# Two transformer layers with sparse, differential, latent and neighbourhood attention

A Trainium2 kernel in Tile, and a series of changes to it. Each change is traced through the code, then its result is given.

The kernel keeps the residual stream feature-major in `XT` and holds each layer's activations as high and low `F32R` parts in `hH` and `hL`. `load_w` streams weight chunks by DMA through rotating `raw`, `wh` and `wl` slots, and TensorE forms three products per pair into PSUM tiles of the tags `acc` and `aux`. In the first layer the input projection runs in four groups of four feature tiles; in the last group `after_block` turns finished columns into attention heads, which are stored back into slots of `hH` and `hL` and multiplied by `w_o` before a gated feed-forward stage. The second layer runs latent attention and neighbourhood attention with meta tokens, then a second feed-forward stage that writes `out`. Tile derives all semaphores and slot releases from the recorded tile accesses, and the pools of each phase are closed with `ph.close()` before the next phase opens its own.

## The inputs

The reference program's inputs, by name, type and shape:

~~~text
x: float32 [1, 256, 2048]
c: float32 [1, 2048]
positions: int32 [1, 256]
w_ada: float32 [1, 2048, 12288]
b_ada: float32 [1, 12288]
g_attn_pre: float32 [1, 2048]
g_attn_post: float32 [1, 2048]
g_ffn_pre: float32 [1, 2048]
g_ffn_post: float32 [1, 2048]
w_in: float32 [1, 2048, 5456]
lambda_q1: float32 [1, 64]
lambda_k1: float32 [1, 64]
lambda_q2: float32 [1, 64]
lambda_k2: float32 [1, 64]
g_diff_sub: float32 [1, 128]
w_o: float32 [1, 2048, 2048]
w_gate: float32 [1, 2048, 5632]
w_up: float32 [1, 2048, 5632]
w_down: float32 [1, 5632, 2048]
meta_tokens_2: float32 [16, 2048]
mix_norm_g_2: float32 [1, 2048]
w_in_2: float32 [1, 2048, 3904]
na_q_g_2: float32 [1, 128]
na_k_g_2: float32 [1, 128]
na_rpb_2: float32 [1, 8, 15, 31]
na_meta_bias_2: float32 [1, 8, 16]
mla_cq_g_2: float32 [1, 512]
mla_ckv_g_2: float32 [1, 256]
w_q_up_2: float32 [1, 512, 1536]
w_kv_up_2: float32 [1, 256, 2048]
mla_q_g_2: float32 [1, 192]
mla_k_g_2: float32 [1, 192]
na_out_g_2: float32 [1, 1024]
mla_out_g_2: float32 [1, 1024]
w_out_2: float32 [1, 2048, 2048]
ffn_norm_g_2: float32 [1, 2048]
w_gate_2: float32 [1, 2048, 5632]
w_up_2: float32 [1, 2048, 5632]
conv_w_2: float32 [1, 3, 5632]
conv_b_2: float32 [1, 5632]
w_down_2: float32 [1, 5632, 2048]
~~~

## The kernel

This version passes the check below. Parts that the changes do not touch are left out, as marked.

~~~python
from contextlib import ExitStack
import concourse.bass as bass
import concourse.tile as tile
from concourse import mybir
from concourse._compat import with_exitstack
from concourse.masks import make_identity
F32 = mybir.dt.float32
F32R = mybir.dt.float32r
I32 = mybir.dt.int32
AF = mybir.ActivationFunctionType
ALU = mybir.AluOpType
AX = mybir.AxisListType
D = 2048
S = 256
KT = D // 128
NM = 16
LEN = NM + S
FF = 5632
FT = FF // 128
HALF = FT // 2
PROJ = 5456
EPS = 1e-6
NEG = -1e30
TAKEN = -3e38
TOPK = 64
_ROWS = [
# ... lines 27 to 32 left out
_ROW = {}
_NROW = 0
for _n, _c in _ROWS:
    _ROW[_n] = _NROW
    _NROW += _c
@with_exitstack
def kernel_body(
    ctx: ExitStack,
    tc: tile.TileContext,
# ... lines 42 to 46 left out
    w_in: bass.AP,
    w_o: bass.AP,
    w_gate: bass.AP,
    w_up: bass.AP,
# ... lines 51 to 62 left out
):
    nc = tc.nc
    CH = 1024
    AHEAD = 3000
    const = ctx.enter_context(tc.tile_pool(name="const", bufs=1))
    res = ctx.enter_context(tc.tile_pool(name="res", bufs=1))
    rawp = ctx.enter_context(tc.tile_pool(name="raw", bufs=4))
    whp = ctx.enter_context(tc.tile_pool(name="wh", bufs=3))
    wlp = ctx.enter_context(tc.tile_pool(name="wl", bufs=3))
    adap = ctx.enter_context(tc.tile_pool(name="ada", bufs=2))
    smallp = ctx.enter_context(tc.tile_pool(name="small", bufs=2))
    accp = ctx.enter_context(tc.tile_pool(name="accp", bufs=4, space=bass.MemoryType.PSUM))
    auxp = ctx.enter_context(tc.tile_pool(name="auxp", bufs=4, space=bass.MemoryType.PSUM))
    def acc_tile():
        return accp.tile([128, 512], F32, tag="acc", name="acc")
    def aux_tile():
        return auxp.tile([128, 512], F32, tag="aux", name="aux")
    ident = const.tile([128, 128], F32, name="ident")
    make_identity(nc, ident)
    ones = const.tile([128, 128], F32, name="ones")
    nc.vector.memset(ones, 1.0)
    halves = const.tile([128, 2, 128], F32, name="halves")
# ... lines 85 to 87 left out
    swap = const.tile([128, 128], F32, name="swap")
    for b in range(4):
        nc.vector.tensor_copy(swap[:, 32 * b:32 * b + 32], ident[:, 32 * (b ^ 1):32 * (b ^ 1) + 32])
    cst = const.tile([128, 760], F32, name="cst")
# ... lines 92 to 96 left out
    vec = const.tile([128, 512], F32, name="vec")
    def v(name, i=0, n=1):
        r = _ROW[name] + i
        return vec[:, r:r + n]
    XT = res.tile([128, KT, LEN], F32, name="XT")
    xreal = XT[:, :, NM:LEN]
    hH = res.tile([128, KT, LEN], F32R, name="hH")
    hL = res.tile([128, KT, LEN], F32R, name="hL")
    mod = res.tile([128, 6, KT], F32, name="mod")
    def rsqrt(src, scale, y, v_, t_, bias=EPS, add=None):
        if add is None:
            nc.vector.tensor_scalar(v_, src, scale, bias, ALU.mult, ALU.add)
        else:
            nc.vector.scalar_tensor_tensor(v_, src, scale, add, ALU.mult, ALU.add)
        nc.scalar.activation(y, v_, AF.Ln)
        nc.scalar.activation(y, y, AF.Exp, scale=-0.5)
        nc.vector.scalar_tensor_tensor(t_, y, -0.5, y, ALU.mult, ALU.mult)
        nc.vector.tensor_mul(t_, t_, v_)
        nc.vector.scalar_tensor_tensor(y, t_, 1.5, y, ALU.add, ALU.mult)
    def split(src, h, l):
        nc.scalar.copy(h, src)
        nc.vector.tensor_sub(l, src, h.bitcast(F32))
    count = [0]
    def load_w(srcs, nk, ncol):
        with tc.high_priority(offset=AHEAD):
            raw = rawp.tile([128, CH], F32, tag="raw", name="raw")
            rv = raw[:, :nk * ncol].rearrange("p (k c) -> p k c", k=nk)
            for dst, src in srcs(rv):
                nc.sync.dma_start(dst, src)
            wh = whp.tile([128, CH], F32R, tag="wh", name="wh")
            wl = wlp.tile([128, CH], F32R, tag="wl", name="wl")
# ... lines 128 to 133 left out
    def block_of(w, k0, nk, c0, ncol):
        return w[k0 * 128:(k0 + nk) * 128, c0:c0 + ncol].rearrange("(k p) c -> p k c", p=128)
    def mm3(ps, wh, wl, xh, xl, first, last):
        nc.tensor.matmul(ps, lhsT=wh, rhs=xh, start=first, stop=False)
        nc.tensor.matmul(ps, lhsT=wh, rhs=xl, start=False, stop=False)
        nc.tensor.matmul(ps, lhsT=wl, rhs=xh, start=False, stop=last)
    def wstat(pss, w, c0, ncol, kts, act, n, first=True, last=True, srcs=None):
        nf = ncol // 128
        kc = CH // ncol
        i = 0
        while i < len(kts):
            m = min(kc, len(kts) - i)
            k0 = kts[i]
            if srcs is None:
                def chunk(rv, k0=k0, m=m):
                    return [(rv, block_of(w, k0, m, c0, ncol))]
            else:
                def chunk(rv, k0=k0, m=m):
                    return srcs(rv, k0, m)
            wh, wl = load_w(chunk, m, ncol)
            for j in range(m):
                xh, xl = act(kts[i + j])
                for f in range(nf):
                    mm3(pss[f][:, 0:n], wh[:, j, f * 128:(f + 1) * 128], wl[:, j, f * 128:(f + 1) * 128],
                        xh, xl, first and i + j == 0, last and i + j == len(kts) - 1)
            i += m
    def ada(which, cb):
        acc = adap.tile([128, 512], F32, tag="adacc", name="adacc")
        with tc.high_priority(offset=AHEAD):
            kc = CH // 512
            for k0 in range(0, KT, kc):
                raw = rawp.tile([128, CH], F32, tag="raw", name="raw")
                rv = raw.rearrange("p (k c) -> p k c", k=kc)
                nc.sync.dma_start(rv, block_of(w_ada, k0, kc, which * D + cb * 512, 512))
                for j in range(kc):
                    if k0 + j == 0:
                        nc.vector.tensor_scalar(acc, rv[:, j, :], csil[:, 0:1], None, ALU.mult)
                    else:
                        nc.vector.scalar_tensor_tensor(acc, rv[:, j, :], csil[:, k0 + j:k0 + j + 1], acc,
                                                       ALU.mult, ALU.add)
        ps = aux_tile()
        for j in range(4):
            nc.tensor.matmul(ps[:, j:j + 1], lhsT=acc[:, j * 128:(j + 1) * 128], rhs=ones[:, 0:1],
                             start=True, stop=True)
        nc.vector.tensor_add(mod[:, which, 4 * cb:4 * cb + 4], ps[:, 0:4], v("b_ada", which * 16 + 4 * cb, 4))
    SHIFT_A, SCALE_A, GATE_A, SHIFT_F, SCALE_F, GATE_F = range(6)
    ph = ExitStack()
    projp = ph.enter_context(tc.tile_pool(name="proj", bufs=1))
    proj = projp.tile([128, 2, PROJ], F32, name="proj")
    cs = projp.tile([128, 2, 3, 24], F32, name="cs")
    cbias = projp.tile([128, 384], F32, name="cbias")
    lam = projp.tile([128, 1], F32, name="lam")
    gds = projp.tile([128, 1], F32, name="gds")
    csil = const.tile([128, KT], F32, name="csil")
    rx = projp.tile([128, S], F32, name="rx")
    with ExitStack() as st:
        stp = st.enter_context(tc.tile_pool(name="start", bufs=2))
        st1 = st.enter_context(tc.tile_pool(name="start1", bufs=1))
        for i in range(0, _NROW, 128):
            n = min(128, _NROW - i)
            pk = stp.tile([128, 128], F32, tag="pk", name="pk")
# ... lines 195 to 201 left out
        pos_i = st1.tile([128, 2], I32, name="pos_i")
        nc.sync.dma_start(pos_i, positions.rearrange("o (t p) -> p (o t)", p=128))
        xt = []
        for t in range(2):
            xs = st1.tile([128, D], F32, name=f"xs{t}")
            nc.sync.dma_start(xs, x[0, t * 128:(t + 1) * 128, :])
            xt.append(xs)
        ms = st1.tile([NM, D], F32, name="ms")
        nc.sync.dma_start(ms, meta)
        posf = st1.tile([128, 2], F32, name="posf")
        nc.vector.tensor_copy(posf, pos_i)
        ang = st1.tile([128, 2, 2, 24], F32, name="ang")
        kk = st1.tile([128, 2, 2, 24], F32, name="kk")
# ... lines 215 to 217 left out
        MAGIC = 12582912.0
# ... lines 219 to 233 left out
        lp = st1.tile([128, 2], F32, name="lp")
# ... lines 235 to 239 left out
        le = st1.tile([128, 2], F32, name="le")
# ... lines 241 to 255 left out
        for k in range(0, KT, 2):
            sq = stp.tile([128, 2, S], F32, tag="sq", name="sq")
# ... lines 258 to 260 left out
        va = stp.tile([128, S], F32, tag="va", name="va")
        ta = stp.tile([128, S], F32, tag="ta", name="ta")
        rsqrt(ps[:, 0:S], 1.0 / D, rx, va, ta)
    NB = 11
    blk = [(b * 512, min(512, PROJ - b * 512)) for b in range(NB)]
    GK = 4
    ORDER = [10, 9, 8, 6, 7, 0, 2, 4, 1, 3, 5]
    atp = ph.enter_context(tc.tile_pool(name="at", bufs=2))
    at1 = ph.enter_context(tc.tile_pool(name="at1", bufs=1))
    def modulated(src, r, kt, sc, sh):
        h32 = atp.tile([128, S], F32, tag="h32", name="h32")
        nc.vector.tensor_mul(h32, src, r)
        nc.vector.tensor_scalar(h32, h32, sc, sh, ALU.mult, ALU.add)
        split(h32, hH[:, kt, 0:S], hL[:, kt, 0:S])
    A1 = at1.tile([128, KT], F32, name="A1")
    def rope(t, c0, nh, dim):
# ... lines 277 to 282 left out
        ra = atp.tile([128, 128], F32, tag="ra", name="ra")
        rb = atp.tile([128, 128], F32, tag="rb", name="rb")
# ... lines 285 to 290 left out
    def to_features(dst, cols):
        for i in range(0, len(cols), 2):
            ps = aux_tile()
            m = min(2, len(cols) - i)
            for j in range(m):
                for t in range(2):
                    nc.tensor.transpose(ps[:, (2 * j + t) * 128:(2 * j + t + 1) * 128],
                                        proj[:, t, cols[i + j]:cols[i + j] + 128], ident)
            nc.scalar.copy(dst[:, i:i + m, :], ps[:, 0:m * 256].rearrange("p (a b) -> p a b", a=m))
    skT = at1.tile([128, 1, S], F32, name="skT")
    ikT = at1.tile([128, S], F32, name="ikT")
    score = at1.tile([128, 384], F32, name="score")
    bias = at1.tile([128, 384], F32, name="bias")
    iw = at1.tile([128, 2, 16], F32, name="iw")
    QR = [(0, 0, 128), (1, 128, 384)]
    def scores(qT, kT):
        ps = aux_tile()
        nc.tensor.matmul(ps[:, 0:128], lhsT=qT[:, 0:128], rhs=kT[:, 0:128], start=True, stop=True)
        nc.tensor.matmul(ps[:, 128:384], lhsT=qT[:, 128:256], rhs=kT[:, 0:256], start=True, stop=True)
        return ps
    seen = [0]
    def index_heads(c0, n, h0):
        iqT = atp.tile([128, 2, S], F32, tag="iqT", name="iqT")
        to_features(iqT, [c0 + 128 * i for i in range(n // 2)])
        for i in range(n // 2):
            for g in range(2):
                h = h0 + 2 * i + g
                ps = scores(iqT[64 * g:64 * g + 64, i, :], ikT[64 * g:64 * g + 64, :])
                rl = atp.tile([128, 384], F32, tag="rl", name="rl")
                nc.scalar.activation(rl, ps[:, 0:384], AF.Relu)
                for t, a, b in QR:
                    w = iw[:, t, h:h + 1]
                    if seen[0] == 0:
                        nc.vector.tensor_scalar(score[:, a:b], rl[:, a:b], w, None, ALU.mult)
                    else:
                        nc.vector.scalar_tensor_tensor(score[:, a:b], rl[:, a:b], w, score[:, a:b],
                                                       ALU.mult, ALU.add)
                seen[0] += 1
    def top_keys():
        nc.vector.tensor_add(score, score, cbias)
        for t, a, b in QR:
            m8 = atp.tile([128, 8], F32, tag="m8", name="m8")
            for _ in range(TOPK // 8):
                nc.vector.max(m8, score[:, a:b])
                nc.vector.match_replace(out=score[:, a:b], in_to_replace=m8, in_values=score[:, a:b], imm_value=TAKEN)
        nc.vector.tensor_scalar(bias, score, TAKEN, 1e30, ALU.is_equal, ALU.mult)
        nc.vector.scalar_tensor_tensor(bias, bias, NEG, cbias, ALU.add, ALU.add)
    def softmax(ps, scale, bias_):
        s = atp.tile([128, 384], F32, tag="s", name="s")
        nc.vector.scalar_tensor_tensor(s, ps[:, 0:384], scale, bias_, ALU.mult, ALU.add)
        mx = atp.tile([128, 2], F32, tag="mx", name="mx")
        sm = atp.tile([128, 2], F32, tag="sm", name="sm")
        e = atp.tile([128, 384], F32, tag="e", name="e")
        for t, a, b in QR:
            nc.vector.tensor_reduce(mx[:, t:t + 1], s[:, a:b], axis=AX.X, op=ALU.max, negate=True)
            nc.scalar.activation(e[:, a:b], s[:, a:b], AF.Exp, bias=mx[:, t:t + 1], accum_out=sm[:, t:t + 1])
        rs = atp.tile([128, 2], F32, tag="rs", name="rs")
        nc.vector.reciprocal(rs, sm)
        return e, rs
    def transposed(p):
        ps = aux_tile()
        nc.tensor.transpose(ps[:, 0:128], p[:, 0:128], ident)
        nc.tensor.transpose(ps[:, 128:256], p[:, 128:256], ident)
        nc.tensor.transpose(ps[:, 256:384], p[:, 256:384], ident)
        pT = atp.tile([128, 384], F32, tag="pT", name="pT")
        nc.scalar.copy(pT, ps[:, 0:384])
        return pT
    def dsa_pair(c0, h0):
        sqT = atp.tile([128, 2, S], F32, tag="sqT", name="sqT")
        to_features(sqT, [c0, c0 + 128])
        for i in range(2):
            e, rs = softmax(scores(sqT[:, i, :], skT[:, 0, :]), 128 ** -0.5, bias)
            for t, a, b in QR:
                nc.gpsimd.tensor_scalar(e[:, a:b], e[:, a:b], rs[:, t:t + 1], None, ALU.mult)
            pT = transposed(e)
            ps = aux_tile()
            nc.tensor.matmul(ps[:, 0:256], lhsT=proj[:, 0, 4224:4352], rhs=pT[:, 0:256], start=True, stop=False)
            nc.tensor.matmul(ps[:, 128:256], lhsT=proj[:, 1, 4224:4352], rhs=pT[:, 256:384], start=False, stop=True)
            split(ps[:, 0:256], hH[:, h0 + i, 0:S], hL[:, h0 + i, 0:S])
    def diff_pair(h0):
        qT = atp.tile([128, 2, S], F32, tag="dqT", name="dqT")
        kT = atp.tile([128, 2, S], F32, tag="dkT", name="dkT")
        to_features(qT, [128 * h0, 128 * h0 + 128])
        to_features(kT, [1024 + 128 * h0, 1024 + 128 * h0 + 128])
        for i in range(2):
# ... lines 376 to 386 left out
            ps = aux_tile()
            nc.tensor.matmul(ps[:, 0:128], lhsT=pT[:, 0:128], rhs=proj[:, 0, vc], start=True, stop=True)
            nc.tensor.matmul(ps[:, 128:256], lhsT=pT[:, 128:256], rhs=proj[:, 0, vc], start=True, stop=False)
            nc.tensor.matmul(ps[:, 128:256], lhsT=pT[:, 256:384], rhs=proj[:, 1, vc], start=False, stop=True)
            o = atp.tile([128, 256], F32, tag="o", name="o")
            oo = atp.tile([128, 128], F32, tag="oo", name="oo")
            ss = atp.tile([128, 2], F32, tag="ss", name="ss")
            va_ = atp.tile([128, 2], F32, tag="va2", name="va2")
            ta_ = atp.tile([128, 2], F32, tag="ta2", name="ta2")
            ro = atp.tile([128, 2], F32, tag="ro", name="ro")
# ... lines 397 to 402 left out
            ps = aux_tile()
            for t in range(2):
                nc.tensor.transpose(ps[:, t * 128:t * 128 + 128], o[:, t * 128:t * 128 + 128], ident)
            nc.scalar.activation(hH[:, 8 + h, 0:S], ps[:, 0:256], AF.Copy, scale=gds)
            nc.vector.scalar_tensor_tensor(hL[:, 8 + h, 0:S], ps[:, 0:256], gds, hH[:, 8 + h, 0:S].bitcast(F32),
                                           ALU.mult, ALU.subtract)
    def after_block(b):
        c0, n = blk[b]
        if b == 10:
            for t in range(2):
                nc.vector.tensor_scalar(iw[:, t, :], proj[:, t, 5440:5456], 16 ** -0.5 * 64 ** -0.5, None, ALU.mult)
                rope(t, 5376, 1, 64)
                rope(t, 5120, 4, 64)
            ik2 = at1.tile([128, 2, 128], F32, name="ik2")
            ps = aux_tile()
            for t in range(2):
                for g in range(2):
                    nc.vector.tensor_copy(ik2[:, t, 64 * g:64 * g + 64], proj[:, t, 5376:5440])
                nc.tensor.transpose(ps[:, t * 128:t * 128 + 128], ik2[:, t, :], ident)
            nc.scalar.copy(ikT, ps[:, 0:256])
            index_heads(5120, 4, 12)
        elif b == 9:
            for t in range(2):
                rope(t, 4608, 8, 64)
            index_heads(4608, 4, 4)
            index_heads(4864, 4, 8)
        elif b == 8:
            for t in range(2):
                rope(t, 4096, 1, 128)
                rope(t, 4352, 4, 64)
            to_features(skT, [4096])
            index_heads(4352, 4, 0)
            top_keys()
        elif b in (6, 7):
            for t in range(2):
                rope(t, c0, 4, 128)
            for i in range(2):
                dsa_pair(c0 + 256 * i, 4 * (b - 6) + 2 * i)
        elif b in (0, 1, 2, 3):
            for t in range(2):
                rope(t, c0, 8, 64)
        else:
            for i in range(2):
                diff_pair(4 * (b - 4) + 2 * i)
    for g in range(KT // GK):
# ... lines 448 to 456 left out
        for b in ORDER:
# ... lines 458 to 460 left out
            for k0 in range(g * GK, (g + 1) * GK, kc):
                wh, wl = load_w(lambda rv, k0=k0: [(rv, block_of(w_in, k0, kc, c0, n))], kc, n)
                for j in range(kc):
                    kt = k0 + j
                    for t in range(2):
                        ts_ = slice(t * 128, t * 128 + 128)
                        nc.tensor.matmul(ps[t][:, 0:n], lhsT=hH[:, kt, ts_], rhs=wh[:, j], start=kt == g * GK, stop=False)
                        nc.tensor.matmul(ps[t][:, 0:n], lhsT=hH[:, kt, ts_], rhs=wl[:, j], start=False, stop=False)
                        nc.tensor.matmul(ps[t][:, 0:n], lhsT=hL[:, kt, ts_], rhs=wh[:, j], start=False,
                                         stop=kt == g * GK + GK - 1)
            for t in range(2):
                if g == 0:
                    nc.scalar.copy(proj[:, t, c0:c0 + n], ps[t][:, 0:n])
                else:
                    nc.vector.tensor_add(proj[:, t, c0:c0 + n], proj[:, t, c0:c0 + n], ps[t][:, 0:n])
            if g == 3:
                after_block(b)
    for cb in range(4):
        ada(GATE_A, cb)
    for cb in range(4):
        ada(SHIFT_F, cb)
    ph.close()
    def hl(n, o=0):
        return lambda kt: (hH[:, kt, o:o + n], hL[:, kt, o:o + n])
    ph = ExitStack()
    mTp = ph.enter_context(tc.tile_pool(name="mT", bufs=1))
    mT = mTp.tile([128, KT, S], F32, name="mT")
    ssum = mTp.tile([128, S], F32, name="ssum")
    rpost = mTp.tile([128, S], F32, name="rpost")
    va = mTp.tile([128, S], F32, name="va")
    ta = mTp.tile([128, S], F32, name="ta")
    gp = mTp.tile([128, KT], F32, name="gp")
    Af = mTp.tile([128, KT], F32, name="Af")
    fp = ph.enter_context(tc.tile_pool(name="ff", bufs=3))
    actp = ph.enter_context(tc.tile_pool(name="act", bufs=1))
    aH = actp.tile([128, HALF, S], F32R, name="aH")
    aL = actp.tile([128, HALF, S], F32R, name="aL")
    def add_square(src, n, total, first):
        if first:
            nc.scalar.activation(total, src, AF.Square)
        else:
            sq = fp.tile([128, LEN], F32, tag="t", name="sq")
            nc.scalar.activation(sq[:, 0:n], src, AF.Square)
            nc.vector.tensor_add(total, total, sq[:, 0:n])
    def total_rsqrt(total, n, y, v_, t_, dim):
        ps = aux_tile()
        nc.tensor.matmul(ps[:, 0:n], lhsT=ones, rhs=total, start=True, stop=True)
        rsqrt(ps[:, 0:n], 1.0 / dim, y, v_, t_)
    nc.vector.tensor_mul(gp, mod[:, GATE_A, :], v("g_attn_post", 0, KT))
    DIFF, DSA = list(range(8)), list(range(8, 16))
    NG = KT // 2
    def mixed(kt):
        return hH[:, (kt + 8) % 16, 0:S], hL[:, (kt + 8) % 16, 0:S]
    def o_evac(pss, grp):
        for f in range(2):
            ft = 2 * grp + f
            nc.scalar.activation(mT[:, ft, :], pss[f][:, 0:S], AF.Copy, scale=gp[:, ft:ft + 1])
            add_square(pss[f][:, 0:S], S, ssum, ft == 0)
    pss2 = [[acc_tile(), acc_tile()] for _ in range(2)]
    for grp in range(2):
        wstat(pss2[grp], w_o, grp * 256, 256, DSA, mixed, S, True, False)
    for grp in range(2):
        wstat(pss2[grp], w_o, grp * 256, 256, DIFF, mixed, S, False, True)
        o_evac(pss2[grp], grp)
    for grp in range(2, NG):
        pss = [acc_tile(), acc_tile()]
        wstat(pss, w_o, grp * 256, 256, DSA + DIFF, mixed, S)
        o_evac(pss, grp)
        if grp in (3, 4, 5, 6):
            ada(SCALE_F, grp - 3)
    nc.vector.scalar_tensor_tensor(Af, mod[:, SCALE_F, :], 1.0, v("g_ffn_pre", 0, KT), ALU.add, ALU.mult)
    def post_norm(total, y):
        total_rsqrt(total, S, y, va, ta, D)
        for kt in range(KT):
            nc.vector.tensor_mul(mT[:, kt, :], mT[:, kt, :], y)
            nc.vector.tensor_add(xreal[:, kt, :], xreal[:, kt, :], mT[:, kt, :])
    post_norm(ssum, rpost)
    for kt in range(KT):
        add_square(xreal[:, kt, :], S, ssum, kt == 0)
    total_rsqrt(ssum, S, rpost, va, ta, D)
    for kt in range(KT):
        h32 = fp.tile([128, LEN], F32, tag="t", name="h32")
        nc.vector.tensor_mul(h32[:, 0:S], xreal[:, kt, :], rpost)
        nc.scalar.activation(hH[:, kt, 0:S], h32[:, 0:S], AF.Identity, scale=Af[:, kt:kt + 1],
                             bias=mod[:, SHIFT_F, kt:kt + 1])
        nc.vector.tensor_scalar(h32[:, 0:S], h32[:, 0:S], Af[:, kt:kt + 1], mod[:, SHIFT_F, kt:kt + 1],
                                ALU.mult, ALU.add)
        nc.vector.tensor_sub(hL[:, kt, 0:S], h32[:, 0:S], hH[:, kt, 0:S].bitcast(F32))
    ALLK = list(range(KT))
    for half in range(2):
        for grp in range(HALF // 2):
            c0 = (half * HALF + 2 * grp) * 128
            pg = [acc_tile(), acc_tile()]
            wstat(pg, w_gate, c0, 256, ALLK, hl(S), S)
            sg = fp.tile([128, 2, LEN], F32, tag="sg", name="sg")
            for f in range(2):
                nc.scalar.activation(sg[:, f, 0:S], pg[f][:, 0:S], AF.Silu)
            pu = [acc_tile(), acc_tile()]
            wstat(pu, w_up, c0, 256, ALLK, hl(S), S)
            for f in range(2):
                nc.vector.tensor_mul(sg[:, f, 0:S], sg[:, f, 0:S], pu[f][:, 0:S])
# ... lines 562 to 568 left out
        for grp in range(NG):
            pss = [acc_tile(), acc_tile()]
            wstat(pss, wd, grp * 256, 256, ks, lambda k: (aH[:, k, :], aL[:, k, :]), S)
            for f in range(2):
                ft = 2 * grp + f
                if half == 0:
                    nc.scalar.copy(mT[:, ft, :], pss[f][:, 0:S])
                else:
                    nc.vector.tensor_add(mT[:, ft, :], mT[:, ft, :], pss[f][:, 0:S])
                    add_square(mT[:, ft, :], S, ssum, ft == 0)
                    nc.gpsimd.tensor_scalar(mT[:, ft, :], mT[:, ft, :], gp[:, ft:ft + 1], None, ALU.mult)
    nc.scalar.preload_act_table_set("natural_log_exp_and_others")
    post_norm(ssum, rpost)
    ph.close()
    NQ = S + 2
    ph = ExitStack()
    b2 = ph.enter_context(tc.tile_pool(name="b2", bufs=1))
    mix = b2.tile([128, KT, NQ], F32, name="mix")
    rh = b2.tile([128, LEN], F32, name="rh")
    tot = b2.tile([128, LEN], F32, name="tot")
    va = b2.tile([128, LEN], F32, name="va2b")
    ta = b2.tile([128, LEN], F32, name="ta2b")
    latx = ExitStack()
    wk = latx.enter_context(tc.tile_pool(name="lat", bufs=1))
    fp = wk
    for kt in range(KT):
        add_square(XT[:, kt, :], LEN, tot, kt == 0)
        nc.scalar.activation(hH[:, kt, :], XT[:, kt, :], AF.Copy, scale=v("mix_norm_g_2", kt))
        nc.vector.scalar_tensor_tensor(hL[:, kt, :], XT[:, kt, :], v("mix_norm_g_2", kt), hH[:, kt, :].bitcast(F32),
                                       ALU.mult, ALU.subtract)
    total_rsqrt(tot, LEN, rh, va, ta, D)
    gcs = b2.tile([128, 4, LEN], F32, name="gcs")
    for i, (tb, g) in enumerate(((cos2, "q_rope"), (sin2, "q_swap"), (cos2, "k_rope"), (sin2, "k_swap"))):
        nc.gpsimd.tensor_scalar(gcs[:, i, :], tb, v(g), None, ALU.mult)
    mb = b2.tile([128, 8, NM], F32, name="mb")
    nc.sync.dma_start(mb, meta_bias.partition_broadcast(128))
    def latent(c0, nt, gname, dim, H, L):
        lat = wk.tile([128, 4, LEN], F32, tag="lat", name="lat")
        tl = wk.tile([128, LEN], F32, tag="tl", name="tl")
        for grp in range(nt // 2):
            pss = [acc_tile(), acc_tile()]
            wstat(pss, w_in2, c0 + grp * 256, 256, ALLK, hl(LEN), LEN)
            for f in range(2):
                i = 2 * grp + f
                nc.vector.tensor_mul(lat[:, i, :], pss[f][:, 0:LEN], rh)
                add_square(lat[:, i, :], LEN, tl, i == 0)
        rl_ = wk.tile([128, LEN], F32, tag="rl_", name="rl_")
        vl = wk.tile([128, LEN], F32, tag="vl", name="vl")
        tt = wk.tile([128, LEN], F32, tag="tt", name="tt")
# ... lines 618 to 621 left out
    cqH, cqL = (b2.tile([128, 4, LEN], F32R, name=n) for n in ("cqH", "cqL"))
    ckH, ckL = (b2.tile([128, 2, LEN], F32R, name=n) for n in ("ckH", "ckL"))
# ... lines 624 to 626 left out
    def kpe_src(rv, k0, m):
        blk_ = block_of(w_in2, k0, m, 3840, 64)
        return [(rv[:, :, 0:64], blk_), (rv[:, :, 64:128], blk_)]
    wstat(ps, w_in2, 3840, 128, ALLK, hl(LEN), LEN, srcs=kpe_src)
    latx.close()
    wk = ph.enter_context(tc.tile_pool(name="wk", bufs=2))
    wk1 = ph.enter_context(tc.tile_pool(name="wk1", bufs=1))
    t1 = ph.enter_context(tc.tile_pool(name="t1", bufs=8))
    fp = t1
    kpe = b2.tile([128, LEN], F32, name="kpe")
    kss = b2.tile([128, LEN], F32, name="kss")
    kr = b2.tile([128, LEN], F32, name="kr")
    sqk = t1.tile([128, LEN], F32, tag="t", name="sqk")
# ... lines 640 to 644 left out
    def roped(dst, src, i):
        ps = aux_tile()
        nc.tensor.matmul(ps[:, 0:LEN], lhsT=swap, rhs=src, start=True, stop=True)
        rt = t1.tile([128, LEN], F32, tag="t", name="rt")
        nc.vector.tensor_mul(rt, ps[:, 0:LEN], gcs[:, i + 1, :])
        nc.gpsimd.tensor_mul(dst, src, gcs[:, i, :])
        nc.vector.tensor_add(dst, dst, rt)
    roped(kr, kpe, 2)
    KB = [(0, NM), (NM, 128), (NM + 128, 128)]
    MIXS = [b2.tile([128, NQ], F32, name=f"mixs{i}") for i in range(2)]
    def attend(psq, scale, biasq, psm, biasm, mkeys, vt, f, pair):
        pT = wk.tile([128, 3, NQ], F32, tag="pT2", name="pT2")
        b1, b0 = aux_tile(), aux_tile()
        for t in range(2):
            mx = wk.tile([128, 1], F32, tag="mx", name="mx")
            sm = wk.tile([128, 1], F32, tag="sm", name="sm")
            rs = wk.tile([128, 1], F32, tag="rs", name="rs")
            e = t1.tile([128, LEN], F32, tag="t", name="e2")
            if biasq is None:
                nc.vector.tensor_reduce(mx, psq[t][:, 0:LEN], axis=AX.X, op=ALU.max, negate=True)
                nc.vector.tensor_scalar(mx, mx, scale, None, ALU.mult)
                nc.scalar.activation(e, psq[t][:, 0:LEN], AF.Exp, bias=mx, scale=scale, accum_out=sm)
            else:
                s = t1.tile([128, LEN], F32, tag="t", name="s2")
                nc.vector.scalar_tensor_tensor(s, psq[t][:, 0:LEN], scale, biasq[:, t, :], ALU.mult, ALU.add)
                nc.vector.tensor_reduce(mx, s, axis=AX.X, op=ALU.max, negate=True)
                nc.scalar.activation(e, s, AF.Exp, bias=mx, accum_out=sm)
            nc.vector.reciprocal(rs, sm)
            nc.gpsimd.tensor_scalar(e, e, rs, None, ALU.mult)
            nc.tensor.transpose(b0[0:NM, t * 128:t * 128 + 128], e[:, 0:NM], ident)
            for kb in (1, 2):
                c = (kb - 1) * 256 + t * 128
                nc.tensor.transpose(b1[:, c:c + 128], e[:, KB[kb][0]:KB[kb][0] + 128], ident)
        nc.scalar.copy(pT[:, 1:3, 2:NQ], b1.rearrange("p (a b) -> p a b", a=2))
        nc.scalar.copy(pT[0:NM, 0, 2:NQ], b0[0:NM, 0:256])
        return pT
    def meta_probs(ps, n, scale, biasm):
        mx = wk.tile([64, 1], F32, tag="mxm", name="mxm")
        sm = wk.tile([64, 1], F32, tag="smm", name="smm")
        e = t1.tile([64, LEN], F32, tag="t", name="em")
        s = t1.tile([64, LEN], F32, tag="t", name="sm2")
# ... lines 686 to 700 left out
    def head_out(pT, vt, ft, g, total, first, full):
        ps = aux_tile()
        nc.tensor.matmul(ps[:, 0:NQ], lhsT=vt[0:NM, 0, :], rhs=pT[0:NM, 0, :], start=True, stop=False)
        for kb in (1, 2):
            o = 0 if full else 2
            nc.tensor.matmul(ps[:, o:NQ], lhsT=vt[:, kb, :], rhs=pT[:, kb, o:NQ], start=False, stop=kb == 2)
        add_square(ps[:, 0:NQ], NQ, total, first)
        nc.scalar.activation(mix[:, ft, :], ps[:, 0:NQ], AF.Copy, scale=g)
    for hp in range(4):
        h0 = 2 * hp
        def q_src(rv, k0, m):
            return [(rv[:, :, i * 128:i * 128 + 128], block_of(w_q_up, k0, m, (h0 + i) * 192, 128)) for i in range(2)]
        def qr_src(rv, k0, m):
            return [(rv[:, :, i * 64:i * 64 + 64], block_of(w_q_up, k0, m, (h0 + i) * 192 + 128, 64)) for i in range(2)]
        def k_src(rv, k0, m):
            return [(rv[:, :, i * 128:i * 128 + 128], block_of(w_kv_up, k0, m, (h0 + i) * 256, 128)) for i in range(2)]
        def v_src(rv):
            return [(rv[:, :, i * 128:i * 128 + 128], block_of(w_kv_up, 0, 2, (h0 + i) * 256 + 128, 128))
                    for i in range(2)]
        cqs = lambda kt: (cqH[:, kt, :], cqL[:, kt, :])
        cks = lambda kt: (ckH[:, kt, :], ckL[:, kt, :])
        qn = wk.tile([128, 2, LEN], F32, tag="qn", name="qn")
        qr = t1.tile([128, LEN], F32, tag="t", name="qr")
        qrr = wk.tile([128, LEN], F32, tag="qrr", name="qrr")
        kn = wk.tile([128, 2, LEN], F32, tag="kn", name="kn")
        krr = wk.tile([128, LEN], F32, tag="krr", name="krr")
        sqs = wk1.tile([128, 2, LEN], F32, tag="sqs", name="sqs")
        sqr = t1.tile([128, LEN], F32, tag="t", name="sqr")
        rr = wk.tile([128, 4, LEN], F32, tag="rr", name="rr")
# ... lines 730 to 735 left out
        for i in range(2):
# ... lines 737 to 741 left out
            rsqrt(ps[:, 0:LEN], 1.0 / 192, rr[:, i, :], t1.tile([128, LEN], F32, tag="t", name="vr"), t1.tile([128, LEN], F32, tag="t", name="tr"))
        pss = [acc_tile(), acc_tile()]
        wstat(pss, None, 0, 256, [0, 1], cks, LEN, srcs=k_src)
        sqs = wk1.tile([128, 2, LEN], F32, tag="sqs", name="sqs")
        for i in range(2):
# ... lines 747 to 750 left out
            rsqrt(ps[:, 0:LEN], 1.0 / 192, rr[:, 2 + i, :], t1.tile([128, LEN], F32, tag="t", name="vr"),
                  t1.tile([128, LEN], F32, tag="t", name="tr"), add=kss)
# ... lines 753 to 759 left out
        vt = wk.tile([128, 3, 256], F32, tag="vt", name="vt")
# ... lines 761 to 770 left out
        for i in range(2):
            hs = slice(64 * i, 64 * i + 64)
            nc.tensor.matmul(psm[32 * i:32 * i + 32, 0:LEN], lhsT=qn[:, i, 0:32], rhs=kn[:, i, :], start=True, stop=False,
                             tile_position=(0, 32 * i))
            nc.tensor.matmul(psm[32 * i:32 * i + 32, 0:LEN], lhsT=qrr[hs, 0:32], rhs=krr[hs, :], start=False, stop=True,
                             tile_position=(64 * i, 32 * i))
        pm = meta_probs(psm, LEN, scale, None)
        pmT = wk1.tile([128, 3, 64], F32, tag="pmT", name="pmT")
        nc.scalar.copy(pmT[:, 1:3, :], pm[:, 64:192].rearrange("p (a b) -> p a b", a=2))
        nc.scalar.copy(pmT[0:NM, 0, :], pm[0:NM, 0:64])
        for i in range(2):
            hs = slice(64 * i, 64 * i + 64)
            psq = []
            for t in range(2):
                ps = aux_tile()
                qs = slice(NM + t * 128, NM + t * 128 + 128)
                nc.tensor.matmul(ps[:, 0:LEN], lhsT=qn[:, i, qs], rhs=kn[:, i, :], start=True, stop=False)
                nc.tensor.matmul(ps[:, 0:LEN], lhsT=qrr[hs, qs], rhs=krr[hs, :], start=False, stop=True)
                psq.append(ps)
            pT = attend(psq, scale, None, None, None, None, None, None, None)
            mc = slice(32 * i + 14, 32 * i + 16)
            nc.gpsimd.tensor_copy(pT[:, 1:3, 0:2], pmT[:, 1:3, mc])
# ... lines 793 to 796 left out
    for hp in range(4):
        h0 = 2 * hp
        qk = []
        for c0, g in ((0, "na_q_g_2"), (1024, "na_k_g_2")):
            pss = [acc_tile(), acc_tile()]
            wstat(pss, w_in2, c0 + h0 * 128, 256, ALLK, hl(LEN), LEN)
            q = wk.tile([128, 2, LEN], F32, tag="qn" if c0 == 0 else "kn", name="q2")
            sqs = wk1.tile([128, 2, LEN], F32, tag="sqs", name="sqs")
            rr = wk.tile([128, 2, LEN], F32, tag="rr2", name="rr2")
            for i in range(2):
# ... lines 807 to 810 left out
                rsqrt(ps[:, 0:LEN], 1.0 / 128, rr[:, i, :], t1.tile([128, LEN], F32, tag="t", name="vr"), t1.tile([128, LEN], F32, tag="t", name="tr"))
# ... lines 812 to 814 left out
        pss = [acc_tile(), acc_tile()]
        wstat(pss, w_in2, 2048 + h0 * 128, 256, ALLK, hl(LEN), LEN)
        vt = wk.tile([128, 3, 256], F32, tag="vt", name="vt")
        for i in range(2):
            vf = t1.tile([128, LEN], F32, tag="t", name="vf")
# ... lines 820 to 830 left out
        pmT = wk1.tile([128, 3, 64], F32, tag="pmT", name="pmT")
        nc.scalar.copy(pmT[0:NM, 0, :], pm[0:NM, 0:64])
        for i in range(2):
            nb = wk.tile([128, 2, LEN], F32, tag="nb", name="nb")
            nbr = wk1.tile([128, 2, S], F32, tag="nbr", name="nbr")
            for t in range(2):
                for r in range(2):
                    dr = 3 - (2 * t + r)
                    nc.sync.dma_start(nbr[64 * r:64 * r + 64, t, :].rearrange("p (a b) -> p a b", a=4),
                                      band[h0 + i, dr:dr + 4].rearrange("a q k -> q a k"))
                nc.gpsimd.tensor_add(nb[:, t, NM:LEN].rearrange("p (a b) -> p a b", a=4),
# ... lines 842 to 850 left out
            pT = attend(psq, na_scale, nb, None, None, None, None, None, None)
            nc.gpsimd.tensor_copy(pT[0:NM, 0, 0:2], pmT[0:NM, 0, 32 * i + 14:32 * i + 16])
            head_out(pT, vt[:, :, i * 128:i * 128 + 128], h0 + i, v("na_out_g_2", h0 + i), MIXS[0], h0 + i == 0, False)
    for part in (1, 0):
        rn = b2.tile([128, NQ], F32, name=f"rn{part}")
        total_rsqrt(MIXS[part], NQ, rn, va[:, 0:NQ], ta[:, 0:NQ], 1024)
        for ft in range(8 * part, 8 * part + 8):
            nc.vector.tensor_mul(mix[:, ft, :], mix[:, ft, :], rn)
            split(mix[:, ft, :], hH[:, ft, 0:NQ], hL[:, ft, 0:NQ])
    xq = XT[:, :, NM - 2:LEN]
    pss2 = [[acc_tile(), acc_tile()] for _ in range(2)]
    def out_evac(pss, grp):
        for f in range(2):
            ft = 2 * grp + f
            nc.vector.tensor_add(xq[:, ft, :], xq[:, ft, :], pss[f][:, 0:NQ])
            add_square(xq[:, ft, :], NQ, tot[:, 0:NQ], ft == 0)
    for grp in range(2):
        wstat(pss2[grp], w_out2, grp * 256, 256, DSA, hl(NQ), NQ, True, False)
    for grp in range(2):
        wstat(pss2[grp], w_out2, grp * 256, 256, DIFF, hl(NQ), NQ, False, True)
        out_evac(pss2[grp], grp)
    for grp in range(2, NG):
        pss = [acc_tile(), acc_tile()]
        wstat(pss, w_out2, grp * 256, 256, DSA + DIFF, hl(NQ), NQ)
        out_evac(pss, grp)
    total_rsqrt(tot[:, 0:NQ], NQ, rh[:, 0:NQ], va[:, 0:NQ], ta[:, 0:NQ], D)
    rf = res.tile([128, NQ], F32, name="rf")
    nc.vector.tensor_copy(rf, rh[:, 0:NQ])
    for kt in range(KT):
        nc.scalar.activation(hH[:, kt, 0:NQ], xq[:, kt, :], AF.Copy, scale=v("ffn_norm_g_2", kt))
        nc.vector.scalar_tensor_tensor(hL[:, kt, 0:NQ], xq[:, kt, :], v("ffn_norm_g_2", kt),
                                       hH[:, kt, 0:NQ].bitcast(F32), ALU.mult, ALU.subtract)
    ph.close()
    ph = ExitStack()
    fp = ph.enter_context(tc.tile_pool(name="ff2", bufs=3))
    actp = ph.enter_context(tc.tile_pool(name="act2", bufs=1))
    aH = actp.tile([128, HALF, S], F32R, name="aH2")
    aL = actp.tile([128, HALF, S], F32R, name="aL2")
    for half in range(2):
        for grp in range(HALF // 2):
            f0 = half * HALF + 2 * grp
            pg = [acc_tile(), acc_tile()]
            wstat(pg, w_gate2, f0 * 128, 256, ALLK, hl(NQ), NQ)
            sg = fp.tile([128, 2, S], F32, tag="sg", name="sg")
            for f in range(2):
                g32 = fp.tile([128, NQ + 2], F32, tag="g32", name="g32")
# ... lines 897 to 904 left out
            pu = [acc_tile(), acc_tile()]
            wstat(pu, w_up2, f0 * 128, 256, ALLK, hl(S, 2), S)
            for f in range(2):
                nc.vector.tensor_mul(sg[:, f], sg[:, f], pu[f][:, 0:S])
# ... lines 909 to 911 left out
        for grp in range(NG):
            pss = [acc_tile(), acc_tile()]
            wstat(pss, wd, grp * 256, 256, ks, lambda k: (aH[:, k, :], aL[:, k, :]), S)
            if half == 0:
                for f in range(2):
                    ft = 2 * grp + f
                    nc.vector.tensor_add(xreal[:, ft, :], xreal[:, ft, :], pss[f][:, 0:S])
            else:
                ps = aux_tile()
                for f in range(2):
                    ft = 2 * grp + f
                    y = fp.tile([128, S], F32, tag="y", name="y")
# ... lines 924 to 926 left out
                yo = fp.tile([128, 2, 256], F32, tag="yo", name="yo")
                nc.scalar.copy(yo, ps.rearrange("p (a b) -> p a b", a=2))
                for t in range(2):
                    nc.sync.dma_start(out[0, t * 128:(t + 1) * 128, grp * 256:grp * 256 + 256], yo[:, t, :])
    ph.close()
_OUTS = [((1, 256, 2048), "float32")]
def _layout(inputs):
    import numpy as np
    g = {k: np.asarray(a) for k, a in inputs.items()}
    def dup(a):
        return np.concatenate([a, a])
    def swp(a):
        return np.concatenate([a[32:], a[:32]])
# ... lines 940 to 944 left out
    }
    packed = np.concatenate([(small[n] if n in small else g[n]).reshape(-1, 128) for n, _ in _ROWS], axis=0)
    p = np.arange(128)
    consts = np.zeros((128, 760), np.float32)
# ... lines 949 to 952 left out
    for c0, rot in ((192, 32), (208, 16)):
        f = np.float32(500000.0) ** (-(np.arange(0, rot, 2, dtype=np.float32) / np.float32(rot)))
        consts[:, c0:c0 + rot // 2] = f[None, :]
    f = np.float32(10000.0) ** (-(np.arange(0, 64, 2, dtype=np.float32) / np.float32(64)))
    ang = (np.arange(LEN, dtype=np.float32)[None, :] * f[p % 32][:, None]).astype(np.float64)
    consts[:, 216:488] = np.cos(ang)
    consts[:, 488:760] = np.sin(ang) * np.where(p % 64 < 32, -1.0, 1.0)[:, None]
# ... lines 960 to 969 left out
def kernel(**inputs):
# ... lines 971 to 977 left out
    for name, a in _layout(inputs).items():
        a = _np.ascontiguousarray(a)
        arrays[f"in_{name}_dram"] = a
        args.append(nc.dram_tensor(f"in_{name}_dram", a.shape, _mybir.dt.from_np(a.dtype), kind="ExternalInput").ap())
    for i, (shape, dtype) in enumerate(_OUTS):
        dt = _mybir.dt.from_np(_np.dtype(dtype))
        args.append(nc.dram_tensor(f"out_{i}_dram", shape, dt, kind="ExternalOutput").ap())
# ... lines 985 to 990 left out
~~~

## The check

Each version is built for the chip and then run in the instruction-level simulator with its race detector on. The run must end, and the outputs must be finite and agree with the reference within bounds. A version can fail by a data race (a PSUM bank conflict among them), a semaphore race, a deadlock, NaN or inf, wrong values, a read of memory that it has not written, or a refusal by the build. The simulator fills memory that was never written with NaN and refuses most reads of bytes that still belong to an earlier tile. Tile gives a tile its slot at its first write; tiles of one tag take their slots in the order in which the code first writes them, while other ready work may be reordered; a deadlock over slots is found when the kernel is built.

## Change 1, to the kernel above

This one passes the check and is taken as given; some later changes start from it.

~~~diff
--- before.py
+++ after.py
@@ -35,6 +35,7 @@
 for _n, _c in _ROWS:
     _ROW[_n] = _NROW
     _NROW += _c
+DBG = {}
 @with_exitstack
 def kernel_body(
     ctx: ExitStack,
@@ -64,6 +65,9 @@
     nc = tc.nc
     CH = 1024
     AHEAD = 3000
+    def dump(name, ap):
+        if name in DBG:
+            nc.sync.dma_start(DBG[name], ap.bitcast(F32) if ap.dtype == F32R else ap)
     const = ctx.enter_context(tc.tile_pool(name="const", bufs=1))
     res = ctx.enter_context(tc.tile_pool(name="res", bufs=1))
     rawp = ctx.enter_context(tc.tile_pool(name="raw", bufs=4))
@@ -479,6 +483,10 @@
         ada(GATE_A, cb)
     for cb in range(4):
         ada(SHIFT_F, cb)
+    dump("proj", proj)
+    dump("hH", hH[:, :, 0:S])
+    dump("hL", hL[:, :, 0:S])
+    dump("score", score)
     ph.close()
     def hl(n, o=0):
         return lambda kt: (hH[:, kt, o:o + n], hL[:, kt, o:o + n])
@@ -534,6 +542,7 @@
         for kt in range(KT):
             nc.vector.tensor_mul(mT[:, kt, :], mT[:, kt, :], y)
             nc.vector.tensor_add(xreal[:, kt, :], xreal[:, kt, :], mT[:, kt, :])
+    dump("mT", mT)
     post_norm(ssum, rpost)
     for kt in range(KT):
         add_square(xreal[:, kt, :], S, ssum, kt == 0)
@@ -546,6 +555,7 @@
         nc.vector.tensor_scalar(h32[:, 0:S], h32[:, 0:S], Af[:, kt:kt + 1], mod[:, SHIFT_F, kt:kt + 1],
                                 ALU.mult, ALU.add)
         nc.vector.tensor_sub(hL[:, kt, 0:S], h32[:, 0:S], hH[:, kt, 0:S].bitcast(F32))
+    dump("x1", XT)
     ALLK = list(range(KT))
     for half in range(2):
         for grp in range(HALF // 2):
@@ -579,6 +589,7 @@
                     nc.gpsimd.tensor_scalar(mT[:, ft, :], mT[:, ft, :], gp[:, ft:ft + 1], None, ALU.mult)
     nc.scalar.preload_act_table_set("natural_log_exp_and_others")
     post_norm(ssum, rpost)
+    dump("x2", XT)
     ph.close()
     NQ = S + 2
     ph = ExitStack()
@@ -851,6 +862,7 @@
             pT = attend(psq, na_scale, nb, None, None, None, None, None, None)
             nc.gpsimd.tensor_copy(pT[0:NM, 0, 0:2], pmT[0:NM, 0, 32 * i + 14:32 * i + 16])
             head_out(pT, vt[:, :, i * 128:i * 128 + 128], h0 + i, v("na_out_g_2", h0 + i), MIXS[0], h0 + i == 0, False)
+    dump("mix", mix)
     for part in (1, 0):
         rn = b2.tile([128, NQ], F32, name=f"rn{part}")
         total_rsqrt(MIXS[part], NQ, rn, va[:, 0:NQ], ta[:, 0:NQ], 1024)
@@ -873,6 +885,7 @@
         pss = [acc_tile(), acc_tile()]
         wstat(pss, w_out2, grp * 256, 256, DSA + DIFF, hl(NQ), NQ)
         out_evac(pss, grp)
+    dump("h2", XT)
     total_rsqrt(tot[:, 0:NQ], NQ, rh[:, 0:NQ], va[:, 0:NQ], ta[:, 0:NQ], D)
     rf = res.tile([128, NQ], F32, name="rf")
     nc.vector.tensor_copy(rf, rh[:, 0:NQ])
~~~

## Change 2, on top of change 1

~~~diff
--- before.py
+++ after.py
@@ -526,9 +526,9 @@
             add_square(pss[f][:, 0:S], S, ssum, ft == 0)
     pss2 = [[acc_tile(), acc_tile()] for _ in range(2)]
     for grp in range(2):
-        wstat(pss2[grp], w_o, grp * 256, 256, DSA, mixed, S, True, False)
+        wstat(pss2[grp], w_o, grp * 256, 256, DSA, hl(S), S, True, False)
     for grp in range(2):
-        wstat(pss2[grp], w_o, grp * 256, 256, DIFF, mixed, S, False, True)
+        wstat(pss2[grp], w_o, grp * 256, 256, DIFF, hl(S), S, False, True)
         o_evac(pss2[grp], grp)
     for grp in range(2, NG):
         pss = [acc_tile(), acc_tile()]
~~~

The edit makes both passes over `w_o` for groups 0 and 1 read activations through `hl(S)` instead of `mixed`, leaving later groups as they are. Two things are to be checked: whether every row block of `w_o` meets the head that `dsa_pair` or `diff_pair` stored in the slot read, and whether each slot of the `DSA` pass is final when read.

`DSA` is 8 to 15 and `DIFF` is 0 to 7, and `wstat` uses the same number for the row block it loads and for the slot it asks of `act`. `dsa_pair` writes slots 0 to 7 through `hH[:, h0 + i, 0:S]`; `diff_pair` writes from slot 8 up through `hH[:, 8 + h, 0:S]`. `hl(S)` returns slot `kt` unshifted. The first pass therefore multiplies the DSA rows 8 to 15 by differential heads, and the second multiplies the rows 0 to 7 by DSA heads. No row block meets its own head in groups 0 and 1.

The last writer of slots 8 to 15 is `diff_pair`, called for blocks 4 and 5; block 5 ends `ORDER`, and all four calls precede these `wstat` calls in the code. Tile records these writes and makes the matmuls wait, so each slot is final when read.

The content is still the wrong head. `o_evac` puts the crossed sums in `mT` tiles 0 to 3, features 0 to 511, and adds their squares to `ssum`, so `post_norm` carries wrong values into every feature of `xreal`.

Verdict: it gives wrong values.

Result: the version gave wrong values.

~~~text
output 0 (1, 256, 2048): relative error 9.613e-01 (under 2e-2 is asked for); farthest at (0, 219, 253): -35.69398498535156 for 21.20063591003418
~~~

## Change 3, on top of change 1

~~~diff
--- before.py
+++ after.py
@@ -407,8 +407,8 @@
             ps = aux_tile()
             for t in range(2):
                 nc.tensor.transpose(ps[:, t * 128:t * 128 + 128], o[:, t * 128:t * 128 + 128], ident)
-            nc.scalar.activation(hH[:, 8 + h, 0:S], ps[:, 0:256], AF.Copy, scale=gds)
-            nc.vector.scalar_tensor_tensor(hL[:, 8 + h, 0:S], ps[:, 0:256], gds, hH[:, 8 + h, 0:S].bitcast(F32),
+            nc.scalar.activation(hH[:, h, 0:S], ps[:, 0:256], AF.Copy, scale=gds)
+            nc.vector.scalar_tensor_tensor(hL[:, h, 0:S], ps[:, 0:256], gds, hH[:, h, 0:S].bitcast(F32),
                                            ALU.mult, ALU.subtract)
     def after_block(b):
         c0, n = blk[b]
~~~

The edit makes `diff_pair` store its results in slot `h` of `hH` and `hL` instead of slot `8 + h`. Two things are to be checked: whether the slots written by `dsa_pair` keep their results until the `w_o` matmuls read them, and whether every slot that `mixed` returns holds the attention output belonging to that row block of `w_o`.

`ORDER` is `[10, 9, 8, 6, 7, 0, 2, 4, 1, 3, 5]`. In the last group, blocks 6 and 7 run `dsa_pair` with `h0` of 0, 2, 4 and 6, filling slots 0 to 7 through `split(ps[:, 0:256], hH[:, h0 + i, 0:S], ...)`. Blocks 4 and 5 come later and run `diff_pair` with `h0` of 0, 2, 4 and 6, two heads each, now stored at slot `h`, which is 0 to 7. Tile orders the second write of a slot after the first, so every DSA head is replaced before the `w_o` matmuls, which come after the whole loop.

`mixed` returns slot `(kt + 8) % 16`. For the `DSA` rows 8 to 15 that is slots 0 to 7, which now hold differential heads. For the `DIFF` rows 0 to 7 it is slots 8 to 15. Those were the projection's `lhsT` in groups 2 and 3, `hH[:, kt, ts_]`, and keep that modulated input.

All values read are written and finite, but no row block of `w_o` gets its head in any of the eight groups, so `mT`, `xreal` and `out` are wrong.

Verdict: it gives wrong values.

Result: the version gave wrong values.

~~~text
output 0 (1, 256, 2048): relative error 1.214e+00 (under 2e-2 is asked for); farthest at (0, 13, 360): -15.91399097442627 for 53.870418548583984
~~~

## Change 4, to the kernel above

~~~diff
--- before.py
+++ after.py
@@ -539,7 +539,7 @@
         add_square(xreal[:, kt, :], S, ssum, kt == 0)
     total_rsqrt(ssum, S, rpost, va, ta, D)
     for kt in range(KT):
-        h32 = fp.tile([128, LEN], F32, tag="t", name="h32")
+        h32 = fp.tile([128, LEN], F32, tag="h32", name="h32")
         nc.vector.tensor_mul(h32[:, 0:S], xreal[:, kt, :], rpost)
         nc.scalar.activation(hH[:, kt, 0:S], h32[:, 0:S], AF.Identity, scale=Af[:, kt:kt + 1],
                              bias=mod[:, SHIFT_F, kt:kt + 1])
~~~

The edit gives the `h32` tile of the feed-forward pre-norm loop its own tag `h32` in pool `ff`, where it shared tag `t` with `sq`. Two things are to be checked: whether the added `h32` slots fit in SBUF beside the other open pools, and whether each `h32` slot is rewritten only after the `tensor_sub` into `hL` has read it.

One `h32` tile is `[128, LEN]` in F32, 272 × 4 = 1,088 bytes per partition, and pool `ff` has `bufs=3`, so the tag adds 3,264 bytes. The printed tiles of this phase then need 20,608 bytes in pool `mT`, 45,056 in `act` and 13,056 in `ff` for `t`, `sg` and `h32`: 78,720 together. The shared pools' printed tiles need about 106,400. The sum, near 185,100, lies under the roughly 208 KiB (212,992 bytes) that the Trainium skill's SBUF page leaves usable. The printed tiles fit, with about 27,800 bytes left for any tiles in left-out lines.

Each `h32` is written by `tensor_mul`, read by the ScalarE activation, rewritten in place by `tensor_scalar` and read by `tensor_sub`. Tile orders the in-place write after the activation's read of the same tile. The 16 tiles pass through three slots, and a slot's release depends on all accessors of its tile, `tensor_sub` included, before the tile of `kt + 3` writes it. No accessor of one `h32` needs a later one, so every release comes. Only columns `0:S` are written and read, and `sq` keeps its own three slots.

Verdict: it passes the check.

Result: the version passed the check.
